# A change to a kernel

A Trainium2 kernel in raw Bass. Each change is traced through the code before it is run; then its result is given, and at the end why.

## The inputs

From the reference program:

~~~python
D_MODEL = 1024
BATCH = 1
SEQ = 512
DEPTH = 2
D_MIX = D_MODEL
SSD_WIDTH = D_MIX // 2
SSD_HEADDIM = 64
SSD_HEADS = SSD_WIDTH // SSD_HEADDIM
SSD_GROUPS = 2
SSD_HEADS_PER_GROUP = SSD_HEADS // SSD_GROUPS
SSD_STATE = 128
SSD_XBC = SSD_WIDTH + 2 * SSD_GROUPS * SSD_STATE
CONV_WIDTH = 4
CHUNK = 128
ATTN_WIDTH = D_MIX - SSD_WIDTH
DIFF_HEAD_DIM = 64
DIFF_HEADS = ATTN_WIDTH // (2 * DIFF_HEAD_DIM)
DIFF_V_DIM = 2 * DIFF_HEAD_DIM
ATTN_QK = DIFF_HEADS * 2 * DIFF_HEAD_DIM
ATTN_V = DIFF_HEADS * DIFF_V_DIM
Q_BLOCK = 128
ROPE_THETA = 10000.0
D_FF = -(-(8 * D_MODEL) // (3 * 256)) * 256
IN_SPLITS = (SSD_WIDTH, SSD_XBC, SSD_HEADS, ATTN_QK, ATTN_QK, ATTN_V)
D_IN_PROJ = SSD_WIDTH + SSD_XBC + SSD_HEADS + 2 * ATTN_QK + ATTN_V
ALPHA = (2 * DEPTH) ** 0.25
BETA = (8 * DEPTH) ** -0.25
N_MOD = 6
EPS = 1e-5
kernel_name = 'hymba_ssd_diffattn_deepnorm_adaln'
_drawn_inputs = setup_inputs
def setup_inputs(seed: int = 0) -> dict:
    key = jax.random.key(seed)
    ks = jax.random.split(key, 22)
    f32 = jnp.float32
    L = DEPTH
    def nrm(k, shape, scale):
        return jax.random.normal(k, shape, f32) * scale
    x = nrm(ks[0], (BATCH, SEQ, D_MODEL), 1.0)
    c = nrm(ks[1], (BATCH, D_MODEL), 1.0)
    w_mod = nrm(ks[2], (L, D_MODEL, N_MOD * D_MODEL), 0.01)
    b_mod = nrm(ks[3], (L, N_MOD * D_MODEL), 0.01)
    w_in = nrm(ks[4], (L, D_MODEL, D_IN_PROJ), D_MODEL ** -0.5)
    conv_w = nrm(ks[5], (L, CONV_WIDTH, SSD_XBC), CONV_WIDTH ** -0.5)
    conv_b = nrm(ks[6], (L, SSD_XBC), 0.02)
    dt0 = jnp.exp(jax.random.uniform(ks[7], (L, SSD_HEADS), f32, math.log(1e-3), math.log(1e-1)))
    dt_bias = dt0 + jnp.log(-jnp.expm1(-dt0))
    a_log = jnp.log(jax.random.uniform(ks[8], (L, SSD_HEADS), f32, 1.0, 16.0))
    d_skip = 1.0 + nrm(ks[9], (L, SSD_HEADS), 0.02)
    ssd_norm_w = 1.0 + nrm(ks[10], (L, SSD_WIDTH), 0.02)
    lam_qk = nrm(ks[11], (L, 4, DIFF_HEAD_DIM), 0.1)
    attn_norm_w = 1.0 + nrm(ks[12], (L, DIFF_V_DIM), 0.02)
    w_out = nrm(ks[13], (L, D_MIX, D_MODEL), BETA * D_MIX ** -0.5)
    ln1_g = 1.0 + nrm(ks[14], (L, D_MODEL), 0.02)
    ln1_b = nrm(ks[15], (L, D_MODEL), 0.02)
    w_gate_up = nrm(ks[16], (L, D_MODEL, 2 * D_FF), D_MODEL ** -0.5)
    w_down = nrm(ks[17], (L, D_FF, D_MODEL), BETA * D_FF ** -0.5)
    ln2_g = 1.0 + nrm(ks[18], (L, D_MODEL), 0.02)
    ln2_b = nrm(ks[19], (L, D_MODEL), 0.02)
    return {'x': x, 'c': c, 'w_mod': w_mod, 'b_mod': b_mod, 'w_in': w_in,
            'conv_w': conv_w, 'conv_b': conv_b, 'dt_bias': dt_bias, 'a_log': a_log,
            'd_skip': d_skip, 'ssd_norm_w': ssd_norm_w, 'lam_qk': lam_qk,
            'attn_norm_w': attn_norm_w, 'w_out': w_out, 'ln1_g': ln1_g, 'ln1_b': ln1_b,
            'w_gate_up': w_gate_up, 'w_down': w_down, 'ln2_g': ln2_g, 'ln2_b': ln2_b}
def setup_inputs(seed=0):
    import zlib
    import numpy as np
    out = dict(_drawn_inputs(seed))
    spreads = {}
    factors = {'b_mod': 3.553, 'conv_b': 5.262, 'd_skip': 8.0, 'ssd_norm_w': 8.0, 'attn_norm_w': 8.0}
    for name, (base, spread) in spreads.items():
        noise = np.random.default_rng([zlib.crc32(name.encode()), seed]).standard_normal(out[name].shape)
        drawn = base * np.exp(spread * noise) if base else spread * noise
        out[name] = __import__('jax').numpy.asarray(drawn.astype(out[name].dtype))
    for name, factor in factors.items():
        out[name] = (out[name] * factor).astype(out[name].dtype)
    return out
~~~

## The kernel

This version passes the check below. Parts that the changes do not touch are left out, as marked.

~~~python
import math
from contextlib import ExitStack
import numpy as np
import concourse.bass as bass
from concourse import mybir
F32 = mybir.dt.float32
F32R = mybir.dt.float32r
BF16 = mybir.dt.bfloat16
ALU = mybir.AluOpType
ACT = mybir.ActivationFunctionType
AXX = mybir.AxisListType.X
P = 128
LAYERS = 2
D = 1024
SEQ = 512
CH = SEQ // P
KD = D // P
HEADS = 8
HDIM = 64
AH = 4
D_FF = 2816
FT = D_FF // P
# ... lines 23 to 25 left out
RING = 4
GROUPS = ["xs", "bc", "q", "k", "v", "z", "out_s0", "out_s1", "out_a0", "out_a1"] + \
    [f"mlp{g}" for g in range(FT // 2)] + ["down0", "down1"]
NG = len(GROUPS)
G_OUT, G_MLP = GROUPS.index("out_s0"), GROUPS.index("mlp0")
MLP_G = FT // 2
U_MLP = 32
U_OUT = 24
U_DOWN = U_MLP + 4 * MLP_G
DOWN_SLABS = FT // 2
UNITS = U_DOWN + 2 * DOWN_SLABS
MOD_BLOCKS = 12
MOD_FRONT = 4
MOD_A = [2] * 4 + [1] * 8 + [0] * 17 + [2, 2, 4]
MOD_DOWN = 12
C_BMOD, C_LN1G, C_LN1B, C_LN2G, C_LN2B = 0, 48, 56, 64, 72
C_CONVW, C_CONVB, C_ATTNW, C_DTB, C_ALOG, C_DSKIP = 80, 112, 120, 121, 129, 137
# ... lines 43 to 51 left out
def raw_of(l, u):
    if u >= UNITS:
        return raw_of(l + 1, u - UNITS)
    if l == 0:
        front = 4 * MOD_FRONT
        if u < U_MLP:
            return front + u + sum(MOD_A[:u])
        i = u - U_MLP
        at = front + sum(MOD_A) + U_MLP
        both = 4 * MLP_G + MOD_DOWN
        return at + 2 * i if i < both else at + both + i
    return raw_of(0, UNITS - 1) + 1 + u
def mod_behind(u):
    first = sum(MOD_A[:u])
# ... lines 66 to 68 left out
def group_of(u):
    if u < U_OUT:
        return u // 4, u % 4, 4
    if u < U_MLP:
        return G_OUT + (u - U_OUT) // 2, (u - U_OUT) % 2, 2
# ... lines 74 to 91 stand in the diff
        base = nc.sbuf_base
        base += -base % 32
        used = [0]
        def place(name, shape, dt, at=None):
            size = int(np.prod(shape[1:])) * (2 if dt == BF16 else 4)
            off = used[0] if at is None else at
# ... lines 98 to 100 left out
        KB = 1024
# ... lines 102 to 108 left out
        f_hi = place("f_hi", [P, FT, SEQ], F32R, F0)
        f_lo = place("f_lo", [P, FT, SEQ], F32R, F0 + 44 * KB)
# ... lines 111 to 115 left out
        zs = place("zs", [P, CH, SEQ], F32, F0 + 32 * KB)
        yt = place("y_tok", [P, CH, SEQ], F32, F0 + 40 * KB)
        bcF = place("bcF", [P, 4, SEQ], F32, F0 + 48 * KB)
        xs_tok = place("xs_tok", [P, CH, SEQ], F32, F0 + 56 * KB)
        y_hi = place("y_hi", [P, KD, SEQ], F32R, F0 + 48 * KB)
# ... lines 121 to 126 left out
        y_lo = place("y_lo", [P, KD, SEQ], F32R, F0 + 64 * KB)
# ... lines 128 to 132 left out
        s1 = place("s1", [P, SEQ], F32, T0)
        s2 = place("s2", [P, SEQ], F32, T0 + 2 * KB)
        sq = place("sq", [P, 2, SEQ], F32, T0 + 4 * KB)
# ... lines 136 to 145 left out
        w_hi = place("w_hi", [P, RING, 2, SEQ], F32R)
        w_lo = place("w_lo", [P, RING, 2, SEQ], F32R)
# ... lines 148 to 166 left out
        nrm = place("norm_small", [P, 6, 8], F32)
# ... lines 168 to 171 left out
        ps = ctx.enter_context(nc.psum_tensor("ps", [P, 8, SEQ], F32))
# ... lines 173 to 182 left out
        slab_split = sem("slab_split")
        slab_used = sem("slab_used")
        bank_done = sem("bank_done")
# ... lines 186 to 231 left out
        z_tanh = sem("z_tanh")
        z_ready = sem("z_ready")
        gated = sem("gated")
        gate_sq = sem("gate_sq")
# ... lines 236 to 246 left out
        wt_ready = sem("wt_ready")
# ... lines 248 to 250 left out
        att_v = sem("att_v")
        att_y0 = sem("att_y0")
        o_scaled = sem("o_scaled")
        tro_mm = sem("tro_mm")
        yo_hi = sem("yo_hi")
        yo_ready = sem("yo_ready")
        ln_r = sem("ln_r")
        ln_s1 = sem("ln_s1")
        ln_sq = sem("ln_sq")
        ln_s2 = sem("ln_s2")
# ... lines 261 to 274 left out
        def wait_loaded(eng, r, it=0, step=0):
            eng.wait_ge(raw_loaded[r % RING], 16 * (r // RING + 1) + (16 * step // RING) * it)
        def wait_used(eng, s, it=0):
# ... lines 278 to 290 left out
        def _(sp):
# ... lines 292 to 322 left out
            for l in range(LAYERS):
# ... lines 324 to 341 left out
                for u in range(U_DOWN, UNITS):
                    load_w(l, u)
                    i = u - U_DOWN
                    if l == 0 and i < MOD_DOWN:
                        lb, blk = mod_block(21 + i // 4)
                        load_mod(raw_of(0, u) + 1, lb, i % 4, blk=blk)
            for k in range(KD):
                sp.wait_ge(out_tile, k + 1)
                sp.dma_start(outT[k * P:(k + 1) * P, :], xr[:, k, :]).then_inc(out_stored, 16)
# ... lines 351 to 384 stand in the diff
                elif i < 10:
                    r = MOD_LAST[i][1]
                else:
                    r = raw_of(0, U_MLP + 4 * (i - 10) + 3) + 1
                pe.wait_ge(slab_split, r + 1 + 8 * it)
                for j in range(4):
                    last = pe.matmul(ps[:, mod_bank(i), j:j + 1], macc[:, j * P:(j + 1) * P], ones[:, 0:1],
                                     start=True, stop=True)
                last.then_inc(mod_mm, 1)
            def dt_project(l):
                pe.wait_ge(wdt_ready, l + 1)
                for k in range(KD):
                    for i, (w, a) in enumerate([(wdt_hi, h_hi), (wdt_lo, h_hi), (wdt_hi, h_lo)]):
                        last = pe.matmul(ps[0:HEADS, 7, :], w[:, k, :], a[:, k, :], start=(k == 0 and i == 0),
                                         stop=(k == KD - 1 and i == 2))
                last.then_inc(dt_mm, 1)
            def dt_turn(l, _):
# ... lines 402 to 449 left out
            def qk(l, t):
# ... lines 451 to 459 left out
                for m in range(2):
                    pe.matmul(ps[:, 4 + m, 0:n], q[:, h, i * P:(i + 1) * P], kpad[:, m, h, 0:n], start=True, stop=False,
                              skip_group_check=True)
                    last = pe.matmul(ps[:, 4 + m, i * P:n], maskb[:, :], identb[:, :], start=False, stop=True,
                                     skip_group_check=True)
                last.then_inc(qk_done, 1)
            def turn_w(l, t):
# ... lines 467 to 472 stand in the diff
            def pv(l, t):
                i, h = divmod(t, AH)
                pe.wait_ge(wt_ready, 16 * l + t + 1)
                if t == 0:
                    pe.wait_ge(v_ready, CH * (l + 1))
                if h == 0 and i:
                    pe.wait_ge(o_copied, CH * l + i)
                    pe.wait_ge(o_sq, CH * l + i)
                for j in range(i + 1):
                    last = pe.matmul(ps[:, 7, h * P:(h + 1) * P], wT[:, t % 2, j, :], v[:, j, h * P:(h + 1) * P],
                                     start=(j == 0), stop=(j == i))
# ... lines 484 to 505 stand in the diff
                    for j in range(4):
# ... lines 507 to 515 stand in the diff
                last.then_inc(ln_stats, 1)
            def ln_spread(n):
# ... lines 518 to 526 stand in the diff
            for l in range(LAYERS):
                def h_tile(k, e=2 * l):
# ... lines 529 to 531 left out
                def y_tile(k):
                    if k == 0:
                        pe.wait_ge(ys_ready, CH * (l + 1))
                    if k == 4:
                        pe.wait_ge(yo_ready, CH * (l + 1))
                frees = {
# ... lines 538 to 543 left out
                    8: lambda m: pe.wait_ge(out_half, 8 * l + 4 + m + 1),
                    9: lambda m: pe.wait_ge(ln_r, 16 * l + m + 1),
# ... lines 546 to 563 stand in the diff
                        cumsum(l)
# ... lines 565 to 568 left out
                def mlp_group(g, first):
                    def free(m):
# ... lines 571 to 579 left out
                def f_tile(k):
                    pe.wait_ge(f_ready, FT * l + k + 1)
                for u in range(U_DOWN, UNITS):
# ... lines 583 to 585 left out
                    if i < DOWN_SLABS:
# ... lines 587 to 593 stand in the diff
        def _(act):
# ... lines 595 to 599 left out
            def hi(l, u, it=0):
                if UNITS * l + u >= LAYERS * UNITS:
                    return
                s = UNITS * l + u
                r = raw_of(l, u)
                wait_loaded(act, r, it, raw_step(l))
                wait_used(act, s - RING, it)
                act.activation(w_hi[:, s % RING, :, :], raw[:, r % RING, :, :], ACT.Copy).then_inc(hi_ready, 1)
            def affine(e, k):
# ... lines 609 to 618 left out
                act.activation(h32[:, k % 2, :], xr[:, k, :], ACT.Identity, bias=vecs[:, VB, k:k + 1],
                               scale=vecs[:, VG, k:k + 1]).then_inc(h32_ready, 1)
                act.wait_ge(h32_ready, 8 * e + k + 1)
                act.activation(h_hi[:, k, :], h32[:, k % 2, :], ACT.Copy).then_inc(h_hi_ready, 1)
            def conv_evac(l, t):
# ... lines 624 to 628 left out
                act.activation(dst, ps[:, t % 4, :], ACT.Identity, bias=prm[:, l, C_CONVB + t:C_CONVB + t + 1],
                               scale=prm[:, l, C_CONVW + 4 * t + 3:C_CONVW + 4 * t + 4]).then_inc(conv_raw, 1)
            def conv_tanhs(l, t):
# ... lines 632 to 634 left out
                src = xsF[:, t, :] if t < 4 else bcF[:, t - 4, :]
                act.activation(conv_th[:, t % 2, :], src, ACT.Tanh).then_inc(conv_tanh, 1)
            def qk_evac(l, t):
# ... lines 638 to 643 stand in the diff
                act.activation(b_tok[:, c, :], ps[:, 7, 256:512], ACT.Copy).then_inc(tok_copied, 1)
                if c:
                    act.wait_ge(m_ready, CH * l + c)
                for hh in range(HEADS):
                    col = c * HEADS + hh
                    last = act.activation(lm[:, hh, :], ps[:, 4 + hh // 4, (hh % 4) * P:(hh % 4 + 1) * P], ACT.Exp,
                                          bias=dts[:, DN, col:col + 1])
                last.then_inc(l_ready, 1)
            def exps(l, t):
# ... lines 653 to 657 left out
                for m in range(2):
                    last = act.activation(prob[:, t % 2, m, 0:n], ps[:, 4 + m, 0:n], ACT.Exp,
# ... lines 660 to 669 left out
            def o_squares(l, i):
                act.wait_ge(pv_done, 16 * l + 4 * i + 4)
                for h in range(AH):
                    last = act.activation(junk[:, h * P:(h + 1) * P], ps[:, 7, h * P:(h + 1) * P], ACT.Square,
                                          accum_out=ssq[:, h:h + 1])
                last.then_inc(o_sq, 1)
            def root(v_sem, value, y_sem, n):
                act.wait_ge(v_sem, value)
                chain(act.activation(nrm[:, 1, 0:n], nrm[:, 0, 0:n], ACT.Ln))
                act.activation(nrm[:, 2, 0:n], nrm[:, 1, 0:n], ACT.Exp, scale=-0.5).then_inc(y_sem, 1)
            def yo_high(l, i):
# ... lines 681 to 698 stand in the diff
                    act.wait_ge(ln_s2, 7 * n + max(m - 2, 1))
                act.activation(sq[:, m % 2, :], xr[:, m, :], ACT.Square).then_inc(ln_sq, 1)
            def ln_head(n):
                root(ln_v, n + 1, ln_y0, 4)
            def mlp_evac(l, it, last=False):
                for j in range(2):
                    act.wait_ge(bank_done, 4 * (NG * l + G_MLP) + j + 1 + 4 * it)
                    act.activation(sq[:, j, :], ps[:, j, :], ACT.Tanh, scale=0.5).then_inc(mlp_th, 1)
                for j in range(2):
                    act.wait_ge(mlp_f, FT * l + j + 1 + 2 * it)
                    act.activation(f_hi[:, bass.ds(2 * it + j, 1), :], h32[:, j:j + 1, :], ACT.Copy).then_inc(f_hi_ready, 1)
# ... lines 710 to 727 left out
            for l in range(LAYERS):
                for u in range(U_MLP):
# ... lines 730 to 735 left out
                    if u == 20:
                        for c in range(CH):
                            act.wait_ge(bank_done, 4 * (NG * l + 4) + c + 1)
# ... lines 739 to 751 stand in the diff
                    if u == 0:
                        act.wait_ge(wdt_loaded, 16 * (l + 1))
                        act.activation(wdt_hi[:, :, :], wdt_raw[:, :, :], ACT.Copy).then_inc(wdt_hi_ready, 1)
                    if u == 4:
# ... lines 756 to 759 left out
                        act.activation(dts[:, DE, :], dts[:, DA, :], ACT.Exp, scale=-1.0).then_inc(dt_exp, 1)
# ... lines 761 to 765 left out
                    if u == 7:
                        act.wait_ge(cs_ready, l + 1)
                        act.activation(dts[:, DEA, :], dts[:, DCS, :], ACT.Exp)
# ... lines 769 to 780 stand in the diff
                            act.wait_ge(trs_mm, CH * l + c + 1)
                            act.activation(y_hi[:, 0:4, c * P:(c + 1) * P], ps[:, c, :].rearrange("p (h t) -> p h t", h=4),
                                           ACT.Copy).then_inc(ys_hi, 1)
# ... lines 784 to 804 stand in the diff
                with act.Fori(1, MLP_G) as g:
                    mlp_evac(l, g - 1)
                    for j in range(4):
                        hi(l, U_MLP + j + 3, it=g)
                for u in range(U_DOWN, UNITS):
# ... lines 810 to 825 stand in the diff
        @block.gpsimd
        def _(pool):
            def rotate(l, t):
                src = q[:, t, :] if t < 4 else kpad[:, 0, t - 4, :]
# ... lines 830 to 865 left out
            for l in range(LAYERS):
# ... lines 867 to 878 left out
                skip_term(l, 3)
# ... lines 880 to 890 stand in the diff
                        next_residual(2 * l + 2, k)
        @block.vector
        def _(dve):
# ... lines 894 to 898 left out
            def split(l, u, it=0):
                if UNITS * l + u >= LAYERS * UNITS:
                    return
                s = UNITS * l + u
                r = raw_of(l, u)
                dve.wait_ge(hi_ready, s + 1 + 4 * it)
                dve.tensor_tensor(w_lo[:, s % RING, :, :], raw[:, r % RING, :, :], w_hi[:, s % RING, :, :].bitcast(F32),
                                  ALU.subtract).then_inc(slab_split, 1)
            def fold_mod(i, j, it=0, loop=0, at=0):
                if i < MOD_FRONT:
                    r = 4 * i + j
                elif i < 10:
                    r = at
                else:
                    r = raw_of(0, U_MLP + 4 * (i - 10) + j) + 1
                step = 8
                wait_loaded(dve, r, it, step)
                if j == 0:
                    if i:
                        dve.wait_ge(mod_mm, i + it)
                    chain(dve.tensor_scalar(macc[:, :], raw[:, r % RING, 0, :], cvec[:, 0:1], None, ALU.mult), loop)
                else:
                    dve.wait_ge(slab_split, r + step * it)
                    chain(dve.scalar_tensor_tensor(macc[:, :], raw[:, r % RING, 0, :], cvec[:, 2 * j:2 * j + 1], macc[:, :],
                                                   ALU.mult, ALU.add), loop)
                dve.scalar_tensor_tensor(macc[:, :], raw[:, r % RING, 1, :], cvec[:, 2 * j + 1:2 * j + 2], macc[:, :],
                                         ALU.mult, ALU.add).then_inc(slab_split, 1)
            def mod_bias(i, it=0):
                lb, blk = mod_block(i)
                dve.wait_ge(mod_mm, i + 1 + it)
                dst = modc[:, lb, bass.ds(4 * it + 4 * blk, 4)]
                bias = prm[:, lb, bass.ds(4 * it + 4 * blk, 4)]
                dve.tensor_tensor(dst, ps[:, mod_bank(i), 0:4], bias, ALU.add).then_inc(mod_col, 1)
# ... lines 932 to 944 left out
            def vectors(e):
                n = e - 1
                m = modc
                if n % 2 == 0:
                    l = n // 2
                    gate, sc, sh = m[:, l, 16:24], m[:, l, 32:40], m[:, l, 24:32]
                    g, b = prm[:, l, C_LN1G:C_LN1G + KD], prm[:, l, C_LN1B:C_LN1B + KD]
                else:
                    l = n // 2
                    dve.wait_ge(mod_col, 24)
                    gate = m[:, l, 40:48]
                    g, b = prm[:, l, C_LN2G:C_LN2G + KD], prm[:, l, C_LN2B:C_LN2B + KD]
                    if l + 1 < LAYERS:
                        sc, sh = m[:, l + 1, 8:16], m[:, l + 1, 0:8]
                if n % 2:
                    gate_vector(n, gate)
                else:
                    dve.wait_ge(mod_col, 10)
                if n == 2 * LAYERS - 1:
                    return
                chain(dve.tensor_scalar(vecs[:, VS, :], sc, 1.0, None, ALU.add))
                dve.tensor_scalar(vecs[:, VAG, :], g, ALPHA, None, ALU.mult)
                dve.tensor_scalar(vecs[:, VAB, :], b, ALPHA, None, ALU.mult)
                dve.tensor_tensor(vecs[:, VG, :], g, vecs[:, VS, :], ALU.mult)
                chain(dve.tensor_tensor(vecs[:, VB, :], b, vecs[:, VS, :], ALU.mult))
                dve.tensor_tensor(vecs[:, VB, :], vecs[:, VB, :], sh, ALU.add).then_inc(vec_ready, 1)
            def residual(n, m):
# ... lines 972 to 974 left out
                dve.wait_ge(bank_done, 4 * g + m % 4 + 1)
                if w == 0 and m == 0:
                    dve.wait_ge(out_half, 8 * (l + 1))
                dve.scalar_tensor_tensor(xr[:, m, :], ps[:, m % 4, :], vecs[:, VGP, m:m + 1], xr[:, m, :], ALU.mult, ALU.add)\
                   .then_inc(ln_r, 1)
                dve.wait_ge(ln_r, 8 * n + m + 1)
                if m == 1:
                    dve.tensor_tensor(s1[:, :], xr[:, 0, :], xr[:, 1, :], ALU.add).then_inc(ln_s1, 1)
# ... lines 983 to 993 stand in the diff
                chain(dve.tensor_tensor(a, a, v0, ALU.mult))
                chain(dve.tensor_scalar(a, a, -0.5, 1.5, ALU.mult, ALU.add))
# ... lines 996 to 1124 left out
            def o_out(l, i):
                dve.wait_ge(pv_done, 16 * l + 4 * i + 4)
                if i:
                    dve.wait_ge(tro_mm, CH * l + i)
                dve.wait_ge(o_sq, CH * l + i + 1)
                dve.tensor_copy(o_tok[:, :], ps[:, 7, :]).then_inc(o_copied, 1)
                dve.tensor_scalar(nrm[:, 0, 0:4], ssq[:, 0:4], 1.0 / P, EPS, ALU.mult, ALU.add).then_inc(att_v, 1)
            def o_scale(l, i):
                dve.wait_ge(att_y0, CH * l + i + 1)
                newton(4)
                o3 = o_tok[:, :].rearrange("p (h d) -> p h d", h=AH)
                dve.tensor_tensor(o3, o3, nrm[:, 3, 0:4].unsqueeze(2).to_broadcast([P, AH, P]), ALU.mult)\
                   .then_inc(o_scaled, 1)
            def yo_low(l, i):
                tok = slice(i * P, (i + 1) * P)
                dve.wait_ge(yo_hi, CH * l + i + 1)
                dve.scalar_tensor_tensor(y_lo[:, 4:8, tok], ps[:, 6, :].rearrange("p (h t) -> p h t", h=4), awc[:, l:l + 1],
                                         y_hi[:, 4:8, tok].bitcast(F32), ALU.mult, ALU.subtract).then_inc(yo_ready, 1)
# ... lines 1143 to 1156 stand in the diff
                    dve.scalar_tensor_tensor(sq[:, j, :], sq[:, j, :], 1.0, ps[:, j, :], ALU.add, ALU.mult).then_inc(mlp_a, 1)
                for j in range(2):
                    dve.wait_ge(bank_done, 4 * (NG * l + G_MLP) + 2 + j + 1 + 4 * it)
                    dve.wait_ge(mlp_a, FT * l + j + 1 + 2 * it)
                    dve.scalar_tensor_tensor(h32[:, j, :], sq[:, j, :], 0.5, ps[:, 2 + j, :], ALU.mult, ALU.mult)\
                       .then_inc(mlp_f, 1)
                for j in range(2):
                    dve.wait_ge(f_hi_ready, FT * l + j + 1 + 2 * it)
                    dve.tensor_tensor(f_lo[:, bass.ds(2 * it + j, 1), :], h32[:, j:j + 1, :],
                                      f_hi[:, bass.ds(2 * it + j, 1), :].bitcast(F32), ALU.subtract).then_inc(f_ready, 1)
# ... lines 1167 to 1197 left out
            for u in range(3):
                split(0, u)
                mod_in_a(u)
            h_low(0, 0)
            h_low(0, 1)
# ... lines 1203 to 1220 stand in the diff
                            fold_mod(10, u + 3 - U_MLP)
                    for i in (7, 9):
                        if u == MOD_LAST[i][0] - 1 and l == 0:
                            mod_bias(i)
                    if u < 3:
# ... lines 1226 to 1244 left out
                    if u == U_OUT:
# ... lines 1246 to 1251 left out
                        for c in range(CH):
                            for g in range(2):
                                gd = slice(g * 256, (g + 1) * 256)
                                last = dve.scalar_tensor_tensor(yt[:, c, gd], yt[:, c, gd],
                                                                nrm[:, 3, 2 * c + g:2 * c + g + 1],
                                                                ssdw_row[:, gd], ALU.mult, ALU.mult)
                            last.then_inc(ys_scaled, 1)
                        for c in range(CH):
                            tok = slice(c * P, (c + 1) * P)
                            dve.wait_ge(ys_hi, CH * l + c + 1)
                            dve.tensor_tensor(y_lo[:, 0:4, tok], ps[:, c, :].rearrange("p (h t) -> p h t", h=4),
                                              y_hi[:, 0:4, tok].bitcast(F32), ALU.subtract).then_inc(ys_ready, 1)
                    for what, t in between(u):
                        if what == "first":
# ... lines 1266 to 1292 stand in the diff
                    if l:
                        return
                    fold_mod(10, (j + 3) % 4, it=it if j == 0 else it + 1, loop=loop)
# ... lines 1296 to 1307 stand in the diff
                with dve.Fori(1, MLP_G) as g:
                    loop = (g - 1) * (4 if l == 0 else 0)
                    mlp_end(l, g - 1)
                    for j in range(4):
                        split(l, U_MLP + j + 3, it=g)
# ... lines 1313 to 1315 left out
                    chained[0] = before + 4 * (MLP_G - 1)
                for u in range(U_DOWN, UNITS):
# ... lines 1318 to 1324 stand in the diff
                    if l == 0 and i in (2, 6, 10):
                        mod_bias(21 + (i - 2) // 4)
                    if i == 11:
                        vectors(2 * l + 2)
                        for m in range(4):
# ... lines 1330 to 1338 stand in the diff
                    dve.wait_ge(ln_t, 8 * 2 * LAYERS)
                    for k in range(KD):
                        dve.tensor_scalar(xr[:, k, :], xr[:, k, :], prm[:, l, C_LN2G + k:C_LN2G + k + 1],
                                          prm[:, l, C_LN2B + k:C_LN2B + k + 1], ALU.mult, ALU.add).then_inc(out_tile, 1)
def kernel(**inputs):
# ... lines 1344 to 1350 left out
    def cols(a):
# ... lines 1352 to 1393 left out
~~~

## The check

Each version is built for the chip and then run in the instruction-level simulator with its race detector on. The run must end, and the outputs must be finite and agree with the reference within bounds. A version can fail by a data race, a semaphore race, a deadlock, NaN or inf, wrong values, a read of memory that it has not written, or a refusal by the build. The simulator fills memory that was never written with NaN and refuses most reads of bytes that still belong to an earlier tile.

## Change 1, to the kernel above

~~~diff
--- before.py
+++ after.py
@@ -74,18 +74,25 @@
     if u < U_DOWN:
         return G_MLP + (u - U_MLP) // 4, u % 4, 4
     return NG - 2 + (u - U_DOWN) // DOWN_SLABS, (u - U_DOWN) % DOWN_SLABS, DOWN_SLABS
-BETWEEN = {8: [("dt", 0)]}
+STEP_COUNT = AH * CH + 2
+AHEAD_OF_OUT = 9
+FIRST_STEP_AT = 39
+Z_PAIR = U_OUT - 2
+BETWEEN = {17: [("dt", 0)]}
 for c in range(CH):
-    BETWEEN[26 + 3 * c] = [("first", c)]
-    BETWEEN[28 + 3 * c] = [("second", c)]
-AHEAD_OF_OUT = 10
-for t in range(AH * CH + 4):
-    at = 38 + t if t < AHEAD_OF_OUT else 2 * U_OUT + t - AHEAD_OF_OUT - 1
+    BETWEEN[2 * (26 + 3 * c) + 1] = [("first", c)]
+    BETWEEN[2 * (28 + 3 * c) + 1] = [("second", c)]
+for t in range(STEP_COUNT):
+    at = FIRST_STEP_AT + t - (t > AHEAD_OF_OUT)
     if t != AHEAD_OF_OUT:
-        BETWEEN.setdefault(min(at, 2 * (U_OUT + 4) - 1), []).append(("step", t))
+        BETWEEN.setdefault(2 * at + 1, []).append(("step_a", t))
+        if t not in (AHEAD_OF_OUT - 1, STEP_COUNT - 1):
+            BETWEEN.setdefault(2 * at + 2, []).append(("step_b", t))
+for c in range(CH):
+    BETWEEN[4 * Z_PAIR + 2 * c + 1].append(("z", c))
 ROPE_AT = {13: [0, 1], 14: [2], 15: [3], 16: [4], 17: [5], 18: [6], 19: [7]}
 def between(u):
-    return BETWEEN.get(2 * u, []) + BETWEEN.get(2 * u + 1, [])
+    return [x for i in range(4) for x in BETWEEN.get(4 * u + i, [])]
 def kernel_body(nc, xT, ccol, w_mod, w_in, w_out, w_gu, w_down, par, ssdw, lamqk, wdt, consts, rope, outT):
     ctx = ExitStack()
     with ctx:
@@ -351,34 +358,43 @@
             sp.wait_ge(out_stored, 16 * KD)
         @block.tensor
         def _(pe):
-            def slab(l, u, act_hi, act_lo, ready, weights_move=False, bank_free=None, it=0):
-                s = UNITS * l + u
+            def slab(l, u, act_hi, act_lo, ready, weights_move=False, bank_free=None, it=0, slabs=1):
                 g, j, n = group_of(u)
                 step = raw_step(l)
-                pe.wait_ge(slab_split, raw_of(l, u) + 1 + step * it)
-                c = s % RING
-                for kk in range(2):
-                    kg = 2 * j + kk
-                    k = kg + (4 if g in (G_OUT + 2, G_OUT + 3) else 0)
-                    ready(k)
+                k0 = 4 if g in (G_OUT + 2, G_OUT + 3) else 0
+                pe.wait_ge(slab_split, raw_of(l, u + slabs - 1) + 1 + step * it)
+                def trio(kg, m, first):
+                    k, kk, c = kg + k0, kg % 2, (UNITS * l + u + kg // 2 - j) % RING
+                    if first:
+                        ready(k)
+                    if kg == 0 and bank_free:
+                        bank_free(m)
+                    cols = slice(m * P, (m + 1) * P)
+                    if weights_move:
+                        pairs = [(act_hi[:, k, cols], w_hi[:, c, kk, :]), (act_hi[:, k, cols], w_lo[:, c, kk, :]),
+                                 (act_lo[:, k, cols], w_hi[:, c, kk, :])]
+                    else:
+                        pairs = [(w_hi[:, c, kk, cols], act_hi[:, k, :]), (w_hi[:, c, kk, cols], act_lo[:, k, :]),
+                                 (w_lo[:, c, kk, cols], act_hi[:, k, :])]
+                    for i, (stat, mov) in enumerate(pairs):
+                        mmi = pe.matmul(ps[:, m, :], stat, mov, start=(kg == 0 and i == 0),
+                                        stop=(kg == 2 * n - 1 and i == 2))
+                    if kg == 2 * n - 1:
+                        mmi.then_inc(bank_done, 1)
+                    elif kg % 2 and m == 3:
+                        mmi.then_inc(slab_used, 1)
+                if slabs == 1:
+                    for kk in range(2):
+                        for m in range(4):
+                            trio(2 * j + kk, m, m == 0)
+                            if m % 2:
+                                between_matmuls(l, u, 2 * kk + m // 2)
+                else:
                     for m in range(4):
-                        if kg == 0 and bank_free:
-                            bank_free(m)
-                        cols = slice(m * P, (m + 1) * P)
-                        if weights_move:
-                            trio = [(act_hi[:, k, cols], w_hi[:, c, kk, :]), (act_hi[:, k, cols], w_lo[:, c, kk, :]),
-                                    (act_lo[:, k, cols], w_hi[:, c, kk, :])]
-                        else:
-                            trio = [(w_hi[:, c, kk, cols], act_hi[:, k, :]), (w_hi[:, c, kk, cols], act_lo[:, k, :]),
-                                    (w_lo[:, c, kk, cols], act_hi[:, k, :])]
-                        for i, (stat, mov) in enumerate(trio):
-                            mmi = pe.matmul(ps[:, m, :], stat, mov, start=(kg == 0 and i == 0),
-                                            stop=(kg == 2 * n - 1 and i == 2))
-                        if kg == 2 * n - 1:
-                            mmi.then_inc(bank_done, 1)
-                    yield_after(l, u, kk)
-                if j < n - 1:
-                    mmi.then_inc(slab_used, 1)
+                        for kg in range(2 * j, 2 * (j + slabs)):
+                            trio(kg, m, m == 0)
+                            if kg % 2:
+                                between_matmuls(l, u, 2 * m + (kg // 2) % 2)
             def mod_reduce(i, it=0):
                 if i < MOD_FRONT:
                     r = 4 * i + 3
@@ -467,6 +483,9 @@
                 pe.wait_ge(w_ready, 16 * l + t + 1)
                 if t:
                     pe.wait_ge(wt_ready, 16 * l + t)
+                if t >= 5 and t % 4 == 1:
+                    pe.wait_ge(yo_hi, CH * l + (t - 1) // 4)
+                    pe.wait_ge(yo_ready, CH * l + (t - 1) // 4)
                 for j in range(t // AH + 1):
                     last = pe.transpose(ps[:, 6, j * P:(j + 1) * P], prob[:, t % 2, 0, j * P:(j + 1) * P], ident)
                 last.then_inc(wt_mm, 1)
@@ -484,22 +503,20 @@
                 last.then_inc(pv_done, 1)
             def turn_o(l, i):
                 pe.wait_ge(o_scaled, CH * l + i + 1)
+                pe.wait_ge(wt_ready, 16 * l + min(4 * i + 5, 16))
                 for h in range(AH):
                     last = pe.transpose(ps[:, 6, h * P:(h + 1) * P], o_tok[:, h * P:(h + 1) * P], ident)
                 last.then_inc(tro_mm, 1)
-            def step(l, t):
+            def step_a(l, t):
                 if t < 16:
                     qk(l, t)
                 if 1 <= t <= 16:
                     turn_w(l, t - 1)
-                if 2 <= t <= 17:
-                    pv(l, t - 2)
-                if t >= 7 and t % 4 == 3:
-                    i = (t - 7) // 4
-                    pe.wait_ge(wt_ready, 16 * l + min(t, 16))
-                    turn_o(l, i)
-                    pe.wait_ge(yo_hi, CH * l + i + 1)
-                    pe.wait_ge(yo_ready, CH * l + i + 1)
+            def step_b(l, t):
+                if t >= 5 and t % 4 == 1:
+                    turn_o(l, (t - 5) // 4)
+                if 1 <= t <= 16:
+                    pv(l, t - 1)
             def turn_ys(l):
                 for c in range(CH):
                     pe.wait_ge(ys_scaled, CH * l + c + 1)
@@ -507,9 +524,8 @@
                         last = pe.transpose(ps[:, c, j * P:(j + 1) * P], yt[:, c, j * P:(j + 1) * P], ident)
                     last.then_inc(trs_mm, 1)
             def ln_sums(n):
-                pe.wait_ge(ln_s1, 7 * (n + 1))
-                pe.wait_ge(ln_s2, 7 * (n + 1))
-                for i, src in enumerate((s1, s2)):
+                for i, (src, done) in enumerate(((s1, ln_s1), (s2, ln_s2))):
+                    pe.wait_ge(done, (KD - 1) * (n + 1))
                     for c in range(CH):
                         last = pe.matmul(ps[:, 4, 4 * i + c:4 * i + c + 1], src[:, c * P:(c + 1) * P], meancol[:, :],
                                          start=True, stop=True)
@@ -518,9 +534,10 @@
                 for i in range(2):
                     pe.wait_ge(ln_diag, 2 * n + i + 1)
                     pe.matmul(ps[:, 5 + i, :], ones, diag[:, i, :, :], start=True, stop=True).then_inc(ln_rows, 1)
-            def yield_after(l, u, kk):
-                for what, t in BETWEEN.get(2 * u + kk, []):
-                    {"dt": dt_turn, "first": ssd_first, "second": ssd_second, "step": step}[what](l, t)
+            def between_matmuls(l, u, quarter):
+                for what, t in BETWEEN.get(4 * u + quarter, []) if u < U_MLP else []:
+                    {"dt": dt_turn, "first": ssd_first, "second": ssd_second, "step_a": step_a, "step_b": step_b,
+                     "z": lambda l, c: None}[what](l, t)
             pe.wait_ge(consts_ready, 1)
             for i in range(MOD_FRONT):
                 mod_reduce(i)
@@ -546,18 +563,25 @@
                 }
                 for u in range(U_MLP):
                     g = group_of(u)[0]
+                    if u == U_OUT:
+                        step_b(l, AHEAD_OF_OUT - 1)
+                        step_a(l, AHEAD_OF_OUT)
+                        step_b(l, AHEAD_OF_OUT)
+                        turn_ys(l)
+                    pair = u in (Z_PAIR, U_OUT + 4, U_OUT + 6)
+                    if u == U_OUT + 4:
+                        step_b(l, STEP_COUNT - 1)
                     if l == 0:
                         for i in MOD_LAST:
                             if max(MOD_LAST[i][0] - 2, 0) == u:
                                 mod_reduce(i)
-                    if u == U_OUT:
-                        step(l, AHEAD_OF_OUT)
-                        turn_ys(l)
+                    if u - 1 in (Z_PAIR, U_OUT + 4, U_OUT + 6):
+                        continue
                     if u < U_OUT:
                         slab(l, u, h_hi, h_lo, h_tile if g == 0 else none, weights_move=GROUPS[g] in "vz",
-                             bank_free=frees.get(g))
+                             bank_free=frees.get(g), slabs=2 if pair else 1)
                     else:
-                        slab(l, u, y_hi, y_lo, y_tile, bank_free=frees.get(g))
+                        slab(l, u, y_hi, y_lo, y_tile, bank_free=frees.get(g), slabs=2 if pair else 1)
                     if u == 3:
                         dt_project(l)
                     if u == 6:
@@ -587,7 +611,8 @@
                         free = lambda m: pe.wait_ge(mlp_a if m < 2 else mlp_f, FT * (l + 1) - 1 + m % 2)
                     else:
                         free = lambda m: pe.wait_ge(ln_r, 16 * l + 8 + m + 1)
-                    slab(l, u, f_hi, f_lo, f_tile, bank_free=free)
+                    if i % DOWN_SLABS != DOWN_SLABS - 1:
+                        slab(l, u, f_hi, f_lo, f_tile, bank_free=free, slabs=2 if i % DOWN_SLABS == DOWN_SLABS - 2 else 1)
                 ln_sums(2 * l + 1)
                 ln_spread(2 * l + 1)
         @block.scalar
@@ -638,6 +663,15 @@
                 act.wait_ge(bank_done, 4 * (NG * l + 2 + t // 4) + t % 4 + 1)
                 dst = q[:, t, :] if t < 4 else kpad[:, 0, t - 4, :]
                 act.activation(dst, ps[:, t % 4, :], ACT.Copy).then_inc(qk_raw, 1)
+            def z_tanhs(l, c):
+                act.wait_ge(bank_done, 4 * (NG * l + 5) + c + 1)
+                act.activation(zs[:, c, :], ps[:, c, :], ACT.Tanh, scale=0.5).then_inc(z_tanh, 1)
+            def gate_squares(l, c):
+                act.wait_ge(gated, CH * l + c + 1)
+                for g in range(2):
+                    last = act.activation(zs[:, c, g * 256:(g + 1) * 256], yt[:, c, g * 256:(g + 1) * 256], ACT.Square,
+                                          accum_out=nrm[:, 5, 2 * c + g:2 * c + g + 1])
+                last.then_inc(gate_sq, 1)
             def ssd_act(l, c):
                 act.wait_ge(ssd_p1, CH * l + c + 1)
                 act.activation(xs_tok[:, c, :], ps[:, 6, :], ACT.Copy)
@@ -681,18 +715,19 @@
                 act.wait_ge(tro_mm, CH * l + i + 1)
                 act.activation(y_hi[:, 4:8, i * P:(i + 1) * P], ps[:, 6, :].rearrange("p (h t) -> p h t", h=4),
                                ACT.Copy, scale=awc[:, l:l + 1]).then_inc(yo_hi, 1)
+            def o_root(l, t):
+                root(att_v, CH * l + (t - 4) // 4 + 1, att_y0, 4)
             def step(l, t):
                 if 1 <= t <= 16:
                     wt_copy(l, t - 1)
                 if t < 16:
                     exps(l, t)
+                if t >= 4 and t % 4 == 0:
+                    o_squares(l, (t - 4) // 4)
+                    if t != AHEAD_OF_OUT - 1:
+                        o_root(l, t)
                 if t >= 5 and t % 4 == 1:
-                    o_squares(l, (t - 5) // 4)
-                if t >= 6 and t % 4 == 2:
-                    i = (t - 6) // 4
-                    root(att_v, CH * l + i + 1, att_y0, 4)
-                if t >= 7 and t % 4 == 3:
-                    yo_high(l, (t - 7) // 4)
+                    yo_high(l, (t - 5) // 4)
             def squares(n, m):
                 act.wait_ge(ln_r, 8 * n + m + 1)
                 if m >= 2:
@@ -739,13 +774,8 @@
                             act.activation(v[:, c, :], ps[:, c, :], ACT.Copy).then_inc(v_ready, 1)
                     if u == 19:
                         act.preload_act_table_set("natural_log_exp_and_others")
-                    if u == U_OUT:
-                        act.preload_act_table_set("exp_and_others")
-                        for c in range(CH):
-                            act.wait_ge(bank_done, 4 * (NG * l + 5) + c + 1)
-                            act.activation(zs[:, c, :], ps[:, c, :], ACT.Tanh, scale=0.5).then_inc(z_tanh, 1)
-                        act.preload_act_table_set("natural_log_exp_and_others")
-                    hi(l, u + 3)
+                    if u not in (U_OUT - 1, U_MLP - 1):
+                        hi(l, u + 3)
                     if u < 3:
                         affine(2 * l, 2 * u + 2)
                         affine(2 * l, 2 * u + 3)
@@ -769,12 +799,8 @@
                         act.activation(dts[:, DDEC, :], dts[:, DDEC, :], ACT.Exp)
                         act.activation(dts[:, DTOT, :], ps[:, 7, 64:96], ACT.Exp).then_inc(cs_exp, 1)
                     if u == U_OUT:
-                        for c in range(CH):
-                            act.wait_ge(gated, CH * l + c + 1)
-                            for g in range(2):
-                                last = act.activation(zs[:, c, g * 256:(g + 1) * 256], yt[:, c, g * 256:(g + 1) * 256], ACT.Square,
-                                                      accum_out=nrm[:, 5, 2 * c + g:2 * c + g + 1])
-                            last.then_inc(gate_sq, 1)
+                        act.preload_act_table_set("natural_log_exp_and_others")
+                        o_root(l, AHEAD_OF_OUT - 1)
                         step(l, AHEAD_OF_OUT)
                         root(ssd_v, l + 1, ssd_y0, 8)
                         for c in range(CH):
@@ -784,21 +810,30 @@
                     for what, t in between(u):
                         if what == "first":
                             ssd_act(l, t)
-                        elif what == "step":
+                        elif what == "step_a":
                             step(l, t)
+                        elif what == "z":
+                            z_tanhs(l, t)
+                            if t:
+                                gate_squares(l, t - 1)
+                            if t == CH - 1:
+                                gate_squares(l, t)
+                    if u == U_OUT - 1:
+                        hi(l, u + 3)
+                    if u == Z_PAIR - 1:
+                        act.preload_act_table_set("exp_and_others")
                     if u == 30:
                         for m in range(4):
                             squares(2 * l, m)
-                hi(l, U_MLP + 3)
                 for m in range(4, 8):
                     squares(2 * l, m)
+                hi(l, U_MLP + 2)
                 ln_head(2 * l)
                 act.preload_act_table_set("exp_and_others")
                 affine(2 * l + 1, 0)
                 affine(2 * l + 1, 1)
                 for j in range(4):
-                    if j:
-                        hi(l, U_MLP + j + 3)
+                    hi(l, U_MLP + j + 3)
                     if j < 3:
                         affine(2 * l + 1, 2 * j + 2)
                         affine(2 * l + 1, 2 * j + 3)
@@ -810,16 +845,16 @@
                     if u == U_DOWN:
                         mlp_evac(l, MLP_G - 1)
                         act.preload_act_table_set("natural_log_exp_and_others")
-                    if u < UNITS - 1 or l + 1 == LAYERS:
+                    if u < UNITS - 1:
                         hi(l, u + 3)
                     if u == U_DOWN + DOWN_SLABS:
                         for m in range(4):
                             squares(2 * l + 1, m)
                 for m in range(4, 8):
                     squares(2 * l + 1, m)
+                hi(l, UNITS - 1 + 3)
                 ln_head(2 * l + 1)
                 if l + 1 < LAYERS:
-                    hi(l, UNITS - 1 + 3)
                     act.preload_act_table_set("exp_and_others")
                     affine(2 * l + 2, 0)
                     affine(2 * l + 2, 1)
@@ -880,11 +915,11 @@
                 rotate(l, 7)
                 for h in range(1, AH):
                     pad(l, h)
-                for m in range(8):
+                for m in range(KD - 1):
                     sum_squares(2 * l, m)
                 for k in range(KD):
                     next_residual(2 * l + 1, k)
-                for m in range(8):
+                for m in range(KD - 1):
                     sum_squares(2 * l + 1, m)
                 if l + 1 < LAYERS:
                     for k in range(KD):
@@ -983,11 +1018,20 @@
                 elif m > 1:
                     dve.wait_ge(ln_s1, 7 * n + m - 1)
                     dve.tensor_tensor(s1[:, :], s1[:, :], xr[:, m, :], ALU.add).then_inc(ln_s1, 1)
+            def last_square(n):
+                dve.wait_ge(ln_sq, 8 * (n + 1))
+                dve.wait_ge(ln_s2, 7 * n + KD - 2)
+                dve.tensor_tensor(s2[:, :], s2[:, :], sq[:, (KD - 1) % 2, :], ALU.add).then_inc(ln_s2, 1)
             def residual_ssd(l, m):
                 dve.wait_ge(xa_ready, 16 * l + m + 1)
                 dve.wait_ge(bank_done, 4 * (NG * l + G_OUT + m // 4) + m % 4 + 1)
                 dve.scalar_tensor_tensor(xr[:, m, :], ps[:, m % 4, :], vecs[:, VGP, m:m + 1], xr[:, m, :], ALU.mult, ALU.add)\
                    .then_inc(out_half, 1)
+            def gate(l, c):
+                dve.wait_ge(z_tanh, CH * l + c + 1)
+                dve.scalar_tensor_tensor(zs[:, c, :], zs[:, c, :], 1.0, ps[:, c, :], ALU.add, ALU.mult).then_inc(z_ready, 1)
+                dve.wait_ge(z_ready, CH * l + c + 1)
+                dve.scalar_tensor_tensor(yt[:, c, :], yt[:, c, :], 0.5, zs[:, c, :], ALU.mult, ALU.mult).then_inc(gated, 1)
             def newton(w):
                 v0, y0, a = nrm[:, 0, 0:w], nrm[:, 2, 0:w], nrm[:, 3, 0:w]
                 chain(dve.tensor_tensor(a, y0, y0, ALU.mult))
@@ -1143,14 +1187,17 @@
             def step(l, t):
                 if 1 <= t <= 16:
                     combine(l, t - 1)
+                if t >= 5 and t % 4 == 1:
+                    o_scale(l, (t - 5) // 4)
                 if t < 16:
                     biggest(l, t)
+                if t >= 4 and t % 4 == 0:
+                    o_out(l, (t - 4) // 4)
+                if t in (STEP_COUNT - 5, STEP_COUNT - 1):
+                    for m in range(4):
+                        residual_ssd(l, m if t == STEP_COUNT - 5 else 4 + m)
                 if t >= 5 and t % 4 == 1:
-                    o_out(l, (t - 5) // 4)
-                if t >= 6 and t % 4 == 2:
-                    o_scale(l, (t - 6) // 4)
-                if t >= 7 and t % 4 == 3:
-                    yo_low(l, (t - 7) // 4)
+                    yo_low(l, (t - 5) // 4)
             def mlp_end(l, it):
                 for j in range(2):
                     dve.wait_ge(mlp_th, FT * l + j + 1 + 2 * it)
@@ -1203,18 +1250,8 @@
             for l in range(LAYERS):
                 e = 2 * l
                 for u in range(U_MLP):
-                    if u == U_OUT:
-                        for c in range(CH):
-                            dve.wait_ge(z_tanh, CH * l + c + 1)
-                            dve.scalar_tensor_tensor(zs[:, c, :], zs[:, c, :], 1.0, ps[:, c, :], ALU.add, ALU.mult)\
-                               .then_inc(z_ready, 1)
-                            dve.wait_ge(z_ready, CH * l + c + 1)
-                            dve.scalar_tensor_tensor(yt[:, c, :], yt[:, c, :], 0.5, zs[:, c, :], ALU.mult, ALU.mult)\
-                               .then_inc(gated, 1)
-                    if u == 26:
-                        for m in range(4):
-                            residual_ssd(l, m)
-                    split(l, u + 3)
+                    if u not in (U_OUT - 1, U_MLP - 1):
+                        split(l, u + 3)
                     if l == 0:
                         mod_in_a(u + 3)
                         if u + 3 >= U_MLP:
@@ -1266,27 +1303,26 @@
                             ssd_mid(l, t)
                         elif what == "second":
                             ssd_end(l, t)
-                        elif what == "step":
+                        elif what == "step_a":
                             step(l, t)
+                        elif what == "z":
+                            gate(l, t)
+                    if u == U_OUT - 1:
+                        split(l, u + 3)
                     for t in ROPE_AT.get(u, []):
                         rope_tile(l, t)
-                    if u == 23:
+                    if u == U_OUT:
                         if l == 0:
                             dve.wait_ge(mod_col, 6)
                         gate_vector(2 * l, modc[:, l, 16:24])
-                    if u == 31:
-                        vectors(2 * l + 1)
-                    if u == 28:
-                        for m in range(4, 8):
-                            residual_ssd(l, m)
                     if u == 30:
                         for m in range(4):
                             residual(2 * l, m)
-                split(l, U_MLP + 3)
-                if l == 0:
-                    fold_mod(10, 3)
+                        vectors(2 * l + 1)
                 for m in range(4, 8):
                     residual(2 * l, m)
+                last_square(2 * l)
+                split(l, U_MLP + 2)
                 ln_scale(2 * l)
                 ln_tiles(2 * l, [0, 1])
                 def mlp_mod(j, it, loop):
@@ -1296,12 +1332,11 @@
                     if j == 2:
                         mod_bias(10, it)
                 for j in range(4):
-                    if j:
-                        split(l, U_MLP + j + 3)
-                        if l == 0:
-                            fold_mod(11, j - 1)
-                            if j == 2:
-                                mod_bias(10)
+                    split(l, U_MLP + j + 3)
+                    if l == 0:
+                        fold_mod(*((11, j - 1) if j else (10, 3)))
+                        if j == 2:
+                            mod_bias(10)
                     if j < 3:
                         ln_tiles(2 * l, [2 * j + 2, 2 * j + 3])
                 before = chained[0]
@@ -1318,7 +1353,7 @@
                     i = u - U_DOWN
                     if i == 0:
                         mlp_end(l, MLP_G - 1)
-                    if i < 2 * DOWN_SLABS - 1 or l + 1 == LAYERS:
+                    if i < 2 * DOWN_SLABS - 1:
                         split(l, u + 3)
                     if l == 0 and i + 3 < MOD_DOWN:
                         fold_mod(21 + (i + 3) // 4, (i + 3) % 4)
@@ -1330,9 +1365,10 @@
                             residual(2 * l + 1, m)
                 for m in range(4, 8):
                     residual(2 * l + 1, m)
+                last_square(2 * l + 1)
+                split(l, UNITS - 1 + 3)
                 ln_scale(2 * l + 1)
                 if l + 1 < LAYERS:
-                    split(l, UNITS - 1 + 3)
                     ln_tiles(2 * l + 1, [0, 1])
                 else:
                     ln_tiles(2 * l + 1, range(KD))
~~~

### Trace

1. Hunks in order.
- `BETWEEN` moves to quarter-slab keys; steps split into `step_a`/`step_b`, with `z` entries added.
- PE `slab` gains `slabs=2` for units 22, 28, 30 and the end of each down group: banks 0-3, `bank_done`, `slab_used`.
- PE `turn_w`/`turn_o` waits on bank 6 move; `ln_sums` waits per source.
- `between_matmuls` is guarded by `u < U_MLP`. The PE loop adds explicit `step_b(8)`, `step_a(9)`, `step_b(9)`, `step_b(17)`.
- ACT: `z_tanhs`, `gate_squares`, `o_root`; `hi` is skipped at u=23 and 31 and issued later.
- Pool: `sum_squares` covers 7 tiles.
- DVE: `last_square`, `gate`, a new step order; `split` is skipped at u=23 and 31 and issued later; `gate_vector` and `vectors` move; the calls before the MLP loop are reordered.

2. Does every BETWEEN key land in a slab that runs? Step t sits at 39+t, one less past 9. `step_a` 0 is key 79 (unit 19, quarter 3), 5 is 89, 8 is 95, 10 is 97, 17 is 111 (unit 27, quarter 3). `step_b` 0 is 80, 7 is 94, 10 is 98, 16 is 110. The z keys 89, 91, 93, 95 already hold `step_a` 5 to 8, so `.append` finds a list. `step_b` 8 and 17 and both halves of 9 are called by hand at units 24 and 28. Each half appears once.

3. Do pair quarters match? Unit 22 has j=2, so kg runs 4 to 7. With `2 * m + (kg // 2) % 2`, m=0 gives 0 and 1, m=3 gives 6 and 7: keys 88 to 95. Bank c ends at kg=7, immediately before key 89+2c, so z(c) follows `bank_done`. Units 28 and 30 have j=0, kg 0 to 3, and give quarters 0 to 7 with no entries left. All keys are consumed.

4. Are `slab_used` and `bank_done` still counted once? For a pair the first slab increments `slab_used` at odd kg with m=3, and the second increments `bank_done` four times, once per m. Singles before a group's end give one `slab_used`. In the down groups n=11: i=0..8 single, i=9 covers 9 and 10, i=10 is skipped, and 11..21 repeat that. Totals are unchanged. The ring slot is `(UNITS*l + u + kg//2 - j) % RING`, correct for both slabs.

5. Can the z pair stall on `hi`? ACT's `hi(25)` at u=22 needs slab 21, finished before the pair. `hi(26)` needs slab 22, used only at m=3, and is issued after z(3) at u=23. DVE's `split(26)` likewise follows `gate(3)`. PE needs split through unit 23, issued at u=20. `mod_in_a(26)` on DVE at u=23 comes before `split(26)`, but `MOD_A[26]` lies in the 17 zeros for units 12 to 28, so no fold is there. This postponement is harmless.

6. Can the out groups stall? DVE step 13 (key 103, unit 25, quarter 3) follows `bank_done` of unit 25. `residual_ssd(0..3)` comes before `yo_low(2)`, whose `turn_o(2)` is `step_b(13)` at key 104 inside slab 26. Step 17 similarly does `residual_ssd(4..7)`, then `yo_low(3)`, with `turn_o(3)` at PE unit 28 before the pair. No cycle appears.

7. Bank 6 reuse: `turn_o` waits for `wt_ready` up to `min(4*i+5, 16)`, so the preceding weight copy has left the bank. `turn_w` at t=5, 9, 13 waits for both `yo_hi` and `yo_ready` before overwriting. The final `yo_ready` is met by `y_tile(4)`. Both readers are covered.

8. Does `ln_s2` still reach 7(n+1)? Pool now covers m up to 6, giving 6, and `last_square` waits for `7 * n + KD - 2` = 7n+6, then gives the seventh. `sq[:, 1]` is complete through `ln_sq` 8(n+1). The count closes.

9. Is the second postponed split, u=31, harmless too? The changed loop is
`if u not in (U_OUT - 1, U_MLP - 1): split(l, u + 3)`
and the fold lines under `if l == 0:` remain: `mod_in_a(u + 3)`, `if u + 3 >= U_MLP:`, `fold_mod(10, u + 3 - U_MLP)`.
At l=0, u=31 the split of unit 34 is skipped, yet `fold_mod(10, 2)` still runs. `split(l, U_MLP + 2)` stands after the loop, after `residual` and `last_square`.

10. Numbers for that fold. In `raw_of(0, 34)`, front=16, `sum(MOD_A)`=8+8+0+8=24, so at=16+24+32=72, i=2, and the raw index is 76. `fold_mod(10, 2)` uses r = 76+1 = 77. With j=2 it takes the else branch: `dve.wait_ge(slab_split, r + step * it)`, that is `slab_split >= 77`.
Each raw slab gives one increment, from `split` or the last operation of `fold_mod`. u=29 does split(32) for raw 72 and fold(10,0) for raw 73, whose j=0 branch has no such wait. u=30 does split(33) for raw 74 and fold(10,1), which waits for 75 and finds raws 0..74 done, then increments for raw 75. The value is then 76. Raw 76 belongs to `split(0, 34)`, which was skipped.

11. Could another increment supply the 77th? The printed increments of `slab_split` are both in DVE helpers. The next is this fold's own final instruction, behind its wait, and `split(0, 34)` is later on the same queue. The intermediate `chain` comes after the wait. PE only waits on or uses the results, and ACT does not increment it. The one-per-raw numbering is also what PE relies on in `raw_of(l, u + slabs - 1) + 1`. The Trainium skill's page "PSUM — Partial Sum Buffer" states that VectorE's queue is strict FIFO, so the later split cannot overtake the blocked instruction. DVE stops at 76.

12. What follows the stop? `residual(0, 4..7)` never issues, so its `ln_r`, the LayerNorm sums and the MLP cannot advance. The move of `vectors` to u=30 needs `mod_col` 10; the deciding `MOD_LAST` lines are left out, and the same iteration contains the `(7, 9)` bias check ahead of it. Even a favourable answer there leaves the certain stop at u=31.

13. Forecast: the pair ordering, z gating and sum counts hold. The postponed `split(0, 34)` sits behind a fold that needs its increment, a self-wait on the DVE queue on every schedule in layer 0. No earlier race or bad read was found, so a hang should be met first.

Verdict before the run: it deadlocks (chance of passing: 3 in 100).

### Result

The version deadlocked.

~~~text
DeadlockException: Deadlock detected!
simulate(): machine quiescent with 42 timeline(s) still parked — deadlock:
  core 0 I-1909: parked on SemWait { wait: SyncWait { sync_type: semaphore, id: 187, ant_name: Some("ln_s1"), wait_mode: sem_ge_imm, wait_value: Some(7), wait_reg: None }, receive_overhead_ns: 29 }
  core 0 I-5422: parked on SemWait { wait: SyncWait { sync_type: semaphore, id: 186, ant_name: Some("ln_r"), wait_mode: sem_ge_imm, wait_value: Some(5), wait_reg: None }, receive_overhead_ns: 4 }
  core 0 I-6472: parked on SemWait { wait: SyncWait { sync_type: semaphore, id: 188, ant_name: Some("ln_sq"), wait_mode: sem_ge_imm, wait_value: Some(5), wait_reg: None }, receive_overhead_ns: 8 }
  core 0 I-7551: parked on SemWait { wait: SyncWait { sync_type: semaphore, id: 111, ant_name: Some("slab_split"), wait_mode: sem_ge_imm, wait_value: Some(77), wait_reg: None }, receive_overhead_ns: 7 }
[cut]
~~~

## Trying a fix

Steps 9 to 12 found it: I-7551, parked on `slab_split` at 77, is `fold_mod(10, 2)` ahead of the postponed `split(0, 34)`. I-5422 (`ln_r` 5) and I-6472 (`ln_sq` 5) follow from the unissued `residual(0, 4)`. The fold must move behind that split.

~~~diff
--- before.py
+++ after.py
@@ -1255,5 +1255,5 @@
                     if l == 0:
                         mod_in_a(u + 3)
-                        if u + 3 >= U_MLP:
+                        if U_MLP <= u + 3 < U_MLP + 2:
                             fold_mod(10, u + 3 - U_MLP)
                     for i in (7, 9):
@@ -1324,4 +1324,6 @@
                 last_square(2 * l)
                 split(l, U_MLP + 2)
+                if l == 0:
+                    fold_mod(10, 2)
                 ln_scale(2 * l)
                 ln_tiles(2 * l, [0, 1])
~~~

The split of raw 76 brings `slab_split` to 77, the fold of raw 77 passes and brings it to 78, and `split(0, 35)` with `fold_mod(10, 3)` continue in raw order. The postponed split needs ACT's `hi(0, 34)`, which follows squares that the residuals now feed. Folds and chained operations keep their number. The remaining risk is a race or wait in the new step order that the hang hid. Chance of passing: 82 in 100.

The patched version passed the check.

The run confirms that the patch cures the hang: the fold of raw 77 now follows the split of raw 76, and the later counts and the new step order also pass (not run on a chip). The pairs, the z gating and `last_square` stay. What it gives up is this one fold's place ahead of the last residuals. Issuing `split(0, 34)` at u=31 again would take back part of the change.

## Why change 1 failed

The deciding rule is the code's one increment per raw slab, together with VectorE's strict FIFO from the skill page on PSUM: a wait on that queue cannot be met by an increment issued later on it. Before the change, `split(l, u + 3)` ran ahead of the fold in the same iteration, which protected these lines. A chip would hang too (not run).

The trace in hindsight. The forecast was right, by the real cause. Steps 9 to 11 decided it. The result also shows that the `mod_col` question of step 12 did not stop DVE earlier. Step 8's count of 6 for Pool rests on the left-out body of `sum_squares`.

To carry over. When a producer call is postponed, check every wait that counts its increment, in that iteration or elsewhere. A wait that needs the increment and stands ahead of the call's new place on the same in-order queue is never met.
